# A change to a kernel

A Trainium2 kernel in Tile. Each change is traced through the code before it is run; then its result is given, and at the end why.

## The inputs

From the reference program:

~~~python
D_MODEL = 1024
BATCH = 1
SEQ = 256
DEPTH = 1
DEC_BATCH = 8
DEC_SEQ = 8
PAST_LEN = 2048
PAGE_SIZE = 128
D_FF = 2816
D_INNER = 2 * D_MODEL
M_HEADDIM = 64
M_HEADS = D_INNER // M_HEADDIM
M_GROUPS = 4
M_HPG = M_HEADS // M_GROUPS
D_STATE = 128
D_CONV = 4
CONV_DIM = D_INNER + 2 * M_GROUPS * D_STATE
SSD_CHUNK = 128
HEAD_DIM = 64
Q_HEADS = D_MODEL // HEAD_DIM
KV_HEADS = 4
Q_PER_KV = Q_HEADS // KV_HEADS
D_ATTN = Q_HEADS * HEAD_DIM
CMP_BLOCK = 32
CMP_HIDDEN = 2 * HEAD_DIM
SEL_BLOCK = 64
SEL_TOPK = 16
WINDOW = 512
Q_BLOCK = 16
NUM_BUCKETS = 32
MAX_DISTANCE = 2048
EPS = 1e-6
PROJ_SIZES = (D_INNER, CONV_DIM, M_HEADS, D_ATTN, 6 * KV_HEADS * HEAD_DIM, 3 * Q_HEADS, 2 * D_MODEL)
D_PROJ = sum(PROJ_SIZES)
kernel_name = 'hybrid_ssd_nsa_macaron_step'
~~~

The reference program's inputs, by name, type and shape:

~~~text
x_prompt: float32 [1, 256, 1024]
x_sample: float32 [8, 8, 1024]
cache_kv: float32 [1, 160, 128, 4, 4, 64]
cache_win: float32 [1, 8, 512, 2, 4, 64]
state_ssm: float32 [1, 8, 32, 64, 128]
state_conv: float32 [1, 8, 3, 3072]
page_table: int32 [8, 16]
rel_bias: float32 [32, 16]
ffn1_norm: float32 [1, 1024]
ffn1_w_in: float32 [1, 1024, 5632]
ffn1_w_out: float32 [1, 2816, 1024]
mix_norm: float32 [1, 1024]
w_in_proj: float32 [1, 1024, 9808]
conv_w: float32 [1, 4, 3072]
conv_b: float32 [1, 3072]
dt_bias: float32 [1, 32]
a_log: float32 [1, 32]
d_skip: float32 [1, 32]
ssm_norm: float32 [1, 2048]
qk_norm: float32 [1, 4, 64]
cmp_pe: float32 [1, 2, 32, 64]
cmp_w1: float32 [1, 2, 32, 64, 128]
cmp_w2: float32 [1, 2, 128, 64]
w_branch_ssm: float32 [1, 2048, 1024]
w_branch_attn: float32 [1, 1024, 1024]
w_out: float32 [1, 1024, 1024]
ffn2_norm: float32 [1, 1024]
ffn2_w_in: float32 [1, 1024, 5632]
ffn2_w_out: float32 [1, 2816, 1024]
~~~

## The kernel

This version passes the check below. Parts that the changes do not touch are left out, as marked.

~~~python
from contextlib import ExitStack
import numpy as np
import concourse.bass as bass
import concourse.tile as tile
from concourse import mybir
from concourse.bass import ds
from concourse._compat import with_exitstack
F32 = mybir.dt.float32
F32R = mybir.dt.float32r
BF16 = mybir.dt.bfloat16
I32 = mybir.dt.int32
AF = mybir.ActivationFunctionType
# ... lines 13 to 18 left out
NB = 8
T = 8
NT = LP + NB * T
# ... lines 22 to 45 left out
def constants():
# ... lines 47 to 56 left out
    for h2 in range(2):
        for hp in range(2):
            for g in range(4):
                for br in range(3):
                    gp[3 * _qh(h2, hp, g) + br, hp, (h2 * 4 + g) * 3 + br] = 1
                for t in range(8):
                    r = ((h2 * 2 + hp) * 4 + g) * 8 + t
                    for br in range(3):
                        gs[3 * _qh(h2, hp, g) + br, br, r] = 1
# ... lines 66 to 86 left out
    um = np.concatenate([(i[None, :] > i[:, None]).astype(np.float32).ravel(), (12.5 - i).astype(np.float32)])
    return c, oh, np.tile(um, (128, 1))
PROJ_Q, PROJ_X, PROJ_Z, PROJ_M = 0, 21, 45, 61
MG = 12
# ... lines 91 to 97 stand in the diff
    def __init__(self):
        self.q, self.credit, self.rate, self.later = [], 0.0, 1.0, []
    def add(self, *gens):
        self.q += gens
# ... lines 102 to 106 left out
    def step(self):
        for _ in range(len(self.q)):
# ... lines 109 to 128 left out
def chain(*gens):
    for x in gens:
        yield from x
def both(*gens):
    gens = list(gens)
    while gens:
        busy = False
        for x in list(gens):
            r = next(x, StopIteration)
            if r is StopIteration:
                gens.remove(x)
            elif r is not IDLE:
                busy = True
                yield
        if gens and not busy:
            yield IDLE
def wait(n):
    for _ in range(n):
        yield
@with_exitstack
def step_kernel(ctx, tc, I, O):
    nc = tc.nc
    pe, v, a, g, sp = nc.tensor, nc.vector, nc.scalar, nc.gpsimd, nc.sync
    ctx.enter_context(tc.manual_schedule())
    S = Sched()
    cp = ctx.enter_context(tc.tile_pool(name="cp", bufs=1))
    hp_ = ctx.enter_context(tc.tile_pool(name="hp", bufs=1))
    wp = ctx.enter_context(tc.tile_pool(name="wp", bufs=2))
    tp = ctx.enter_context(tc.tile_pool(name="tp", bufs=2))
    ps = ctx.enter_context(tc.tile_pool(name="ps", bufs=2, space=PSUM))
    dp = ctx.enter_context(tc.tile_pool(name="dp", bufs=1, space=DRAM))
    def bank(tag, shape=(128, 512)):
        bufs = dict(pd=3, sc=2, pt=2, po=1)[tag]
        t = ps.tile([128, 512], F32, tag=tag, bufs=bufs, name=f"ps_{tag}")[: shape[0], : int(np.prod(shape[1:]))]
        if len(shape) == 3:
            t = t.rearrange("p (a b) -> p a b", a=shape[1])
        elif len(shape) == 4:
            t = t.rearrange("p (a b c) -> p a b c", a=shape[1], b=shape[2])
        return t
    par = cp.tile([128, P_END], F32, name="par")
    con = cp.tile([128, C_KEEP], F32, name="con")
    pt = cp.tile([1, 128], I32, name="pt")
# ... lines 171 to 175 left out
    ident = C("id")
# ... lines 177 to 179 left out
    def gcopy(out, src):
        g.tensor_scalar(out, src, 1.0, 0.0, op0=ALU.mult, op1=ALU.add)
    def flat(t):
        return t.rearrange("p a b -> p (a b)")
    def rsqrt(out, src, scale, shape, pool, tag, tmp=None):
        if tmp is None:
            x = pool.tile(shape, F32, tag=tag + "x", name=tag + "x", bufs=1)
            t = pool.tile(shape, F32, tag=tag + "t", name=tag + "t", bufs=1)
        else:
            x, t = tmp
        v.tensor_scalar(x, src, scale, EPS, op0=ALU.mult, op1=ALU.add)
        v.tensor_scalar(t.bitcast(I32), x.bitcast(I32), 1, None, op0=ALU.logical_shift_right)
        v.tensor_scalar(out.bitcast(I32), t.bitcast(I32), -1, 0x5F3759DF, op0=ALU.mult, op1=ALU.add)
        for _ in range(3):
            v.tensor_tensor(t, out, out, op=ALU.mult)
            v.scalar_tensor_tensor(t, t, -0.5, x, op0=ALU.mult, op1=ALU.mult)
            v.scalar_tensor_tensor(out, t, 1.5, out, op0=ALU.add, op1=ALU.mult)
# ... lines 197 to 223 left out
    st = dict(load=0, split=0, raw={}, hl={})
# ... lines 225 to 229 left out
            r = wp.tile([128, 1024], F32, tag="raw", bufs=NRAW, name="wraw")
# ... lines 231 to 246 left out
            v.tensor_tensor(l[:, :n], st["raw"].pop(i)[:, :n], st["hl"][i][0][:, :n], op=ALU.subtract)
# ... lines 248 to 270 left out
    class Squares:
        def __init__(self, n, delay=0):
            self.n, self.i, self.delay = n, 0, delay
        def square(self, x):
            if self.i == 0:
                self.acc = self.last = tp.tile([128, NT], F32, tag="sqa", bufs=1, name="sqa")
            else:
                self.last = tp.tile([128, NT], F32, tag="sq", name="sq")
# ... lines 279 to 283 left out
        def add(self, x):
            self.square(x)
            self.gather(g)
            if self.i == self.n:
                S.defer(self.delay, self.sums)
# ... lines 289 to 302 left out
        def roots(self, rs, scale=1.0 / D):
# ... lines 304 to 317 left out
    def norm_scale(sq, pool):
        rsb = pool.tile([128, NT], F32, name="rsb")
        rs = tp.tile([128, 3], F32, tag="nrs", bufs=1, name="nrs")
        def spread():
            bc = bank("pt", (128, NT))
# ... lines 323 to 327 left out
    def norm_apply(x, sq, gcol, hh, hl, fill=0):
        S.flush()
        for _ in range(fill):
            S.step()
        rs = tp.tile([128, 3], F32, tag="nrs", bufs=1, name="nrs")
        sq.roots(rs)
        bc = bank("pd", (128, NT))
        spread_rows(bc, rs)
        for _ in range(fill):
            S.step()
        last = None
        for k in range(9):
# ... lines 340 to 345 left out
            last = h
# ... lines 347 to 388 left out
    fp = f1.enter_context(tc.tile_pool(name="fp", bufs=1))
    x = fp.tile([128, 8, NT], F32, tag="x", name="x")
    warm = bank("po", (128, 128))
    for _ in range(12):
# ... lines 393 to 401 left out
    kcv = hp_.tile([128, 8 * NT], F32, tag="OT", name="kcv")
# ... lines 403 to 408 left out
    held, LAG = [], 1
    raws, parts, w1q, loaded = {}, {}, [None] * 4, []
# ... lines 411 to 438 left out
        parts[s, q] = [h]
# ... lines 440 to 470 left out
    def cmp_stream():
# ... lines 472 to 479 left out
        yield from wait(4)
# ... lines 481 to 486 left out
        oht = fp.tile([NBK + 1, TL - 2048], F32, tag="hid", bufs=1, name="oht")
# ... lines 488 to 490 left out
        yield from wait(2)
        for _ in range(4):
# ... lines 493 to 515 left out
        for s in range(NS):
            c, b = divmod(s, NB)
            ph = bank("sc", (128, 256))
            for q in range(4):
# ... lines 520 to 522 left out
                if nxt[0] < NS:
                    if (nxt[0], 1, 7) not in loaded:
# ... lines 525 to 527 left out
                        yield from wait(8)
# ... lines 529 to 546 left out
                if q == 3:
                    hid = fp.tile([128, 4, 16, 4], F32, tag="hid", bufs=1, name="hid")
# ... lines 549 to 568 left out
    def cmp_keys():
        rsqrt(krs, kss, 1.0 / 64, [128, NB, 2], cp, "kr")
        qr = par[:, P_QR : P_QR + 64]
        kr = kraw.rearrange("p b a d -> p (b a) d")
        yield
        for q in range(2):
            h = slice(8 * q, 8 * q + 8)
            v.tensor_tensor(kr[:, h], kr[:, h], flat(krs)[:, h].unsqueeze(2).to_broadcast([128, 8, 64]), op=ALU.mult)
            v.tensor_tensor(kr[:, h], kr[:, h], qr.unsqueeze(1).to_broadcast([128, 8, 64]), op=ALU.mult)
            yield
        yield from wait(4)
        for q in range(2):
            p = bank("sc")
            for i in range(4):
                pe.transpose(p[:, 128 * i : 128 * i + 128], kT[:, 4 * q + i, :], ident)
            a.copy(flat(kT[:, 4 * q : 4 * q + 4, :]), p)
            yield
# ... lines 586 to 604 left out
    S.rate = RATE[0]
# ... lines 606 to 611 left out
    hl = hp_.tile([128, 8, NT], F32R, tag="hl", name="hl")
    norm_apply(x, sq, P_NM, hh, hl, 3)
    S.drain()
    sp.dma_start(xsp, x)
    f1.close()
    at = ExitStack()
    ap_ = at.enter_context(tc.tile_pool(name="ap", bufs=1))
# ... lines 619 to 631 left out
    gcopy(idb, ident[:32, :32])
    cst = ExitStack()
    cvs = cst.enter_context(tc.tile_pool(name="cvs", bufs=1))
    a1 = ExitStack()
    pp = a1.enter_context(tc.tile_pool(name="pp", bufs=1))
    qn = pp.tile([128, 8, NT], F32, name="qn")
# ... lines 638 to 641 left out
    kTp = pp.tile([128, 2, 8], F32, name="kTp")
    vcp = pp.tile([8, 4, 64], F32, name="vcp")
    gtp = pp.tile([128, 4, 24], F32, name="gtp")
# ... lines 645 to 654 stand in the diff
        sp.dma_start(w1b[:, c], I["w1c"][:, c])
    tr0 = trev[0:16, :]
    def load_bias(dst, k0, n, step=1):
# ... lines 658 to 665 stand in the diff
        for h2 in range(2):
            for hp in range(2):
                src = bass.AP(tensor=tr0.tensor, offset=tr0.offset + (h2 * 8 + hp * 4) * TL + DC - 255,
                              ap=[[1, 64], [TL, 4], [1, 256]])
                sp.dma_start(pbr[64 * hp : 64 * hp + 64, 4 * h2 : 4 * h2 + 4, :], src)
        flip = st["blob"][:, 4600:4728]
        sp.dma_start(flip, I["con"][:, C_KEEP : C_KEEP + 128])
        load_bias(tb, PAST, 8)
        load_bias(cb, 31, 64, 32)
        yield from wait(8)
        for q in range(4):
            p = bank("sc")
# ... lines 678 to 702 stand in the diff
                j = P_QN + (2 if i < 10 else 3)
                kr2 = kraw2[:, i - 8, :]
                v.scalar_tensor_tensor(kr2, kr2, par[:, j : j + 1], bc, op0=ALU.mult, op1=ALU.mult)
# ... lines 706 to 711 stand in the diff
                src = qn[r, 4 * h2 : 4 * h2 + 4, 256:].rearrange("p g (b t) -> p b g t", b=NB)
                gcopy(qbs[r, :, h2, 32 * hp : 32 * hp + 32].rearrange("p b (g t) -> p b g t", g=4), src)
        yield
    def gates_rows():
        gc = st["blob"][:48, 0:432]
        sp.dma_start(gc, I["con"][0:48, _C["gs"][0] : C_END])
        yield from wait(4)
        p = bank("pt", (128, 192))
# ... lines 720 to 726 stand in the diff
        yield
        p = bank("pt", (128, 96))
        for qc in range(4):
            for hp in range(2):
                pe.matmul(p[64 * hp : 64 * hp + 64, 24 * qc : 24 * qc + 24], gsg[:, 64 * qc : 64 * qc + 64],
                          gc[:, 384 + 24 * hp : 408 + 24 * hp], start=True, stop=True)
        v.tensor_copy(flat(gtp), p)
        yield
    R = slice(64, 96)
    def decays():
        X, u, s, s2, q = (st["blob"][R, 3000 + NT * i : 3000 + NT * (i + 1)] for i in range(5))
# ... lines 738 to 740 left out
        yield from wait(2)
# ... lines 742 to 752 left out
            if k % 2:
                yield
        v.scalar_tensor_tensor(q, q, 1.0, s, op0=ALU.add, op1=ALU.mult)
# ... lines 756 to 762 stand in the diff
        keep = st["blob"][R, 4728:5048]
        v.memset(keep, 1.0)
        for z in (keep[:, 0:256:128], keep[:, 256::8]):
# ... lines 766 to 768 left out
        for lo, hi in ((0, 128), (128, 256)):
            v.tensor_scalar(te[:, lo:hi], cs[:, lo:hi], cs[:, hi - 1 : hi], -1.0, op0=ALU.subtract, op1=ALU.mult)
        c3 = cs[:, 256:].rearrange("p (b t) -> p b t", b=NB)
        v.tensor_tensor(te[:, 256:].rearrange("p (b t) -> p b t", b=NB), c3[:, :, 7:8].to_broadcast([32, NB, 8]), c3,
                        op=ALU.subtract)
        yield from wait(3)
# ... lines 775 to 777 left out
        sp.dma_start(ascr[0], cs)
        sp.dma_start(ascr[1], ec)
        yield from wait(4)
        p = bank("pt", (128, 2, 3, 32))
        p2 = bank("pt", (128, 4, 32))
        for j, s_ in enumerate((y, cs, te)):
            for c in range(2):
                pe.transpose(p[:, c, j, :], s_[:, 128 * c : 128 * c + 128], ident[R, 64:96])
            twice(p2[:, j, :], s_[:, 256:], ident[R, 64:96])
        twice(p2[:, 3, :], ec[:, 256:], ident[R, 64:96])
        v.tensor_copy(tk.rearrange("p a b c -> p (a b c)"), p.rearrange("p a b c -> p (a b c)"))
        v.tensor_copy(flat(tks), flat(p2))
        g.memset(er, 0.0)
        yield from wait(2)
        for b in range(NB):
# ... lines 793 to 799 stand in the diff
                        last[R].unsqueeze(1).to_broadcast([32, 32, 10]), op=ALU.mult)
        yield from wait(2)
        p = bank("sc", (128, NT))
        pe.matmul(p, ones[R, :], flat(ex[R]), start=True, stop=True, tile_position=(64, 0))
        v.tensor_copy(flat(cdb), p)
        yield
    def values_tok():
        for t in range(2):
            pv = bank("pt")
            for i in range(4):
# ... lines 810 to 831 stand in the diff
        for br in range(2):
            v.tensor_tensor(s[:, br], p4[:, :, br], tb.unsqueeze(1).to_broadcast([128, NB, 8]), op=ALU.add)
            v.reduce_max(mtl[:, :, br, 0], s[:, br], axis=AX.X)
            v.tensor_tensor(s[:, br], s[:, br], mtl[:, :, br, 0:1].to_broadcast([128, NB, 8]), op=ALU.subtract)
        a.activation(s.rearrange("p r b k -> p (r b k)"), s.rearrange("p r b k -> p (r b k)"), AF.Exp)
        for br in range(2):
            v.reduce_sum(mtl[:, :, br, 1], s[:, br], axis=AX.X)
# ... lines 839 to 848 stand in the diff
        po = [bank("sc"), bank("pt")]
        for b in range(NB):
            for br in range(2):
                r = slice(64 * br, 64 * br + 64)
                for c in range(4):
                    pe.matmul(po[br][32 * c : 32 * c + 32, 64 * b : 64 * b + 64], pm[r, b, 32 * c : 32 * c + 32],
                              vst[r, 64 * c : 64 * c + 64], start=True, stop=True, tile_position=(64 * br, 32 * c))
        for br in range(2):
            a.copy(otl[:, :, br, :], po[br].rearrange("p (b d) -> p b d", b=NB))
# ... lines 858 to 874 stand in the diff
            v.scalar_tensor_tensor(flat(hid), th, 1.0, y, op0=ALU.add, op1=ALU.mult)
            yield from wait(2)
            p = bank("pt", (8, 256))
            for h in range(4):
                w = P_W2 + 64 * c
# ... lines 880 to 890 stand in the diff
        p = bank("pt")
        for h2 in range(2):
            pe.transpose(p[:, 8 * h2 : 8 * h2 + 8], flat(kr[:, 2 * h2 : 2 * h2 + 2, :]), ident[:8, :8])
# ... lines 894 to 908 stand in the diff
        v.reduce_max(m, s, axis=AX.X)
        v.tensor_tensor(s, s, mb_, op=ALU.subtract)
        a.activation(s, s, AF.Exp)
# ... lines 912 to 916 left out
        yield from wait(4)
        im = bank("pt", (128, 128))
# ... lines 919 to 921 left out
        ic = pq.tile([128, 2, 32, 2], F32, name="ic")
        v.tensor_copy(ic.rearrange("p a b c -> p (a b c)"), im)
        ib = pq.tile([128, 2, 32], F32, name="ib")
# ... lines 925 to 931 stand in the diff
            v.tensor_tensor(U[j], sj, si, op=ALU.is_gt)
            g.tensor_tensor(U[j], U[j], um, op=ALU.mult)
        yield from wait(4)
        cs = pq.tile([128, 2, 30], F32, name="rkc")
        for j in range(2):
            v.reduce_sum(rk[:, j, :], U[j], axis=AX.X)
            v.reduce_sum(cs[:, j, :], U[j].rearrange("p i j -> p j i"), axis=AX.X)
            yield from wait(2)
# ... lines 940 to 952 stand in the diff
        yield from wait(6)
        for j in range(2):
            mp = bank("sc", (32, 512))
# ... lines 956 to 976 stand in the diff
        st_.close()
        yield
    prs = [cvs.tile([128, 347], F32, name=f"pr{i}") for i in range(2)]
# ... lines 980 to 982 left out
    sp.dma_start(scv, I["sconv"])
    v.tensor_scalar(cwh, par[:, P_CW : P_CW + 120], 0.5, None, op0=ALU.mult)
    for t in prs:
        g.memset(t[:, 0:3], 0.0)
    def conv_unit(n, i, p):
        pr = prs[n % 2]
        ps_ = pr[:, 259:347].rearrange("p (b k) -> p b k", b=NB)
        gcopy(ps_[:, :, 0:3], scv[:, i])
        a.copy(pr[:, 3:259], p[:, 0:256])
        a.copy(ps_[:, :, 3:11], p[:, 256:320].rearrange("p (b t) -> p b t", b=NB))
        gcopy(ncv[:, i, 0:3], pr[:, 256:259])
        gcopy(ncv[:, i, 3:27].rearrange("p (b k) -> p b k", b=NB), ps_[:, :, 8:11])
        o = cvs.tile([128, 344], F32, tag="cvo", bufs=2, name="cvo")
        th = cvs.tile([128, 344], F32, tag="cvt", bufs=2, name="cvt")
        w = lambda k: cwh[:, 4 * i + k : 4 * i + k + 1]
        g.tensor_scalar(o, pr[:, 0:344], w(0), cwh[:, 96 + i : 97 + i], op0=ALU.mult, op1=ALU.add)
        def taps():
            for k in range(1, 4):
                v.scalar_tensor_tensor(o, pr[:, k : k + 344], w(k), o, op0=ALU.mult, op1=ALU.add)
            a.activation(th, o, AF.Tanh)
        def gate():
            v.scalar_tensor_tensor(xbc[:, i, 0:256], th[:, 0:256], 1.0, o[:, 0:256], op0=ALU.add, op1=ALU.mult)
            oS = o[:, 256:344].rearrange("p (b k) -> p b k", b=NB)
            tS = th[:, 256:344].rearrange("p (b k) -> p b k", b=NB)
            v.scalar_tensor_tensor(xbc[:, i, 256:].rearrange("p (b t) -> p b t", b=NB), tS[:, :, 3:11], 1.0,
                                   oS[:, :, 3:11], op0=ALU.add, op1=ALU.mult)
        S.defer(2, taps)
        S.defer(4, gate)
    def prompt_attn():
        a0.close()
        pr_stack = ExitStack()
        pl = pr_stack.enter_context(tc.tile_pool(name="pr", bufs=1))
# ... lines 1015 to 1023 left out
        def cmp_a(qc):
# ... lines 1025 to 1028 left out
            sc = pl.tile([128, 8, 8], F32, tag="psc", name="psc")
# ... lines 1030 to 1040 left out
            gq = gtp[:, qc].rearrange("p (u r) -> p u r", r=3)
# ... lines 1042 to 1044 left out
        def cmp_b(qc, q):
            nb, sc = 2 * (qc + 1), pend["c"]
# ... lines 1047 to 1050 left out
        def scores(i):
            qc, u = divmod(i, 8)
            nk, k0 = 64 * (qc + 1), 192 - 64 * qc
# ... lines 1054 to 1056 left out
            m = pl.tile([128, 4], F32, tag="pm", bufs=5, name="pm")
# ... lines 1058 to 1064 left out
        def norm(i):
            qc, u = divmod(i, 8)
            nk = 64 * (qc + 1)
            P, m = pend["s", i]
            v.reciprocal(m[:, 2:4], m[:, 2:4])
            for br in range(2):
                o = 3 * u + 1 + br
                g.tensor_scalar(P[:, br, :nk], P[:, br, :nk], m[:, 2 + br : 3 + br], gtp[:, qc, o : o + 1], op0=ALU.mult,
                                op1=ALU.mult)
        def transposes(i):
            qc = i // 8
            nk = 64 * (qc + 1)
            P = pend.pop(("s", i))[0]
            tps = bank("pt")
            pT = pl.tile([128, 4, 128], F32, tag="pT", bufs=2, name="pT")
            for k in range((nk + 127) // 128):
                n = min(128, nk - 128 * k)
                for br in range(2):
                    o = (k * 2 + br) * 128
                    pe.transpose(tps[:n, o : o + 128], P[:, br, 128 * k : 128 * k + n], ident)
            for k in range((nk + 127) // 128):
                n = min(128, nk - 128 * k)
                a.copy(flat(pT[:n, 2 * k : 2 * k + 2, :]), tps[:n, 256 * k : 256 * k + 256])
            pend["t", i] = pT
        def values(i):
            qc, u = divmod(i, 8)
            nk, h2, nb = 64 * (qc + 1), u // 4, 2 * (qc + 1)
            nt = (nk + 127) // 128
            pT = pend.pop(("t", i))
            if u == 0:
                pend["po"] = bank("po", (128, 8, 64))
            po = pend["po"]
            for hp in range(2):
                h = slice(64 * hp, 64 * hp + 64)
                for br in range(2):
                    o = 128 * h2 + 64 * hp
                    for k in range(nt):
                        n = min(128, nk - 128 * k)
                        pe.matmul(po[h, u, :], vtp[:n, k, br, o : o + 64], pT[:n, 2 * k + br, h], start=br + k == 0,
# ... lines 1104 to 1110 stand in the diff
        yield from wait(4)
        cmp_b(0, 0)
        cmp_b(0, 1)
        for i in range(3):
# ... lines 1115 to 1120 left out
        for i in range(32):
            qc, u = divmod(i, 8)
# ... lines 1123 to 1130 left out
            if qc < 3:
                if u == 1:
                    build(qc + 1)
                elif u == 2:
                    cmp_a(qc + 1)
                elif u == 4:
                    cmp_b(qc + 1, 0)
# ... lines 1138 to 1143 stand in the diff
        ready["prompt"] = True
    def sample_attn():
        sk = ExitStack()
        pl = sk.enter_context(tc.tile_pool(name="sl", bufs=1))
        bias = pl.tile([128, PAST], F32, name="bias")
        load_bias(bias, 0, PAST)
        wb = pl.tile([128, 8], F32, name="wb")
        sp.dma_start(wb, I["wm"])
        v.tensor_tensor(wb, wb, bias[:, 1536:1544], op=ALU.add)
        KV, pend = {}, {}
# ... lines 1154 to 1160 stand in the diff
            b, u = divmod(i, 5)
            t = KV[i] = ring[i % len(ring)]
            if u == 4:
                sp.dma_start(t, I["cwin"][b].rearrange("p (t f) -> p t f", t=4))
# ... lines 1165 to 1173 stand in the diff
                ms = pl.tile([128, 16], F32, tag="ms", bufs=3, name="ms")
                pend["mx", b] = ms[:, 0:8], ms[:, 8:16]
            mx, sm = pend["mx", b]
            p = bank("sc")
# ... lines 1178 to 1180 left out
            if u < 4:
                pe.matmul(p, msk[:, b, :], idb[:, 8 * u : 8 * u + 8].unsqueeze(2).to_broadcast([32, 8, 64]), start=False,
# ... lines 1183 to 1194 left out
        def transposes(i):
            P = pend.pop(("s", i))
            tps = bank("pt")
            for j in range(4):
                pe.transpose(tps[:, 128 * j : 128 * j + 128], P[:, 128 * j : 128 * j + 128], ident)
            pT = pl.tile([128, 4, 128], F32, tag="sT", bufs=2, name="sT")
            a.copy(flat(pT), tps)
            pend["t", i] = pT
        def values(i):
            b, u = divmod(i, 5)
            pT, V = pend.pop(("t", i)), KV.pop(i)
            if u == 0:
                pend["o"] = bank("po", (128, 5, 64))
            po = pend["o"]
# ... lines 1209 to 1252 left out
        yield from wait(10)
# ... lines 1254 to 1274 left out
        yield from wait(4)
# ... lines 1276 to 1281 left out
        v.tensor_copy(st["OT"][:, :, 256:].rearrange("p u (b t) -> p b u t", b=NB),
                      p.rearrange("p (b u t) -> p b u t", b=NB, u=8))
# ... lines 1284 to 1286 left out
    def ssd():
        s3 = ExitStack()
        sx = s3.enter_context(tc.tile_pool(name="sx", bufs=1))
# ... lines 1290 to 1313 left out
        def stage_a(i):
# ... lines 1315 to 1321 left out
            cb = sx.tile([128, 128], F32, tag="cbt", bufs=2, name="cbt")
# ... lines 1323 to 1344 left out
        def parts(i):
            if i >= 12 or items[i][1] < 2:
                return
            xdt, xde, (bs, bt) = pend["x", i]
            xh = sx.tile([128, 512], F32R, tag="xh", bufs=1, name="xh")
            xl = sx.tile([64, 512], F32R, tag="xl", bufs=1, name="xl")
            a.copy(xh, xde)
            v.tensor_tensor(bs[64:128], bt[64:128], bs[64:128], op=ALU.subtract)
            bz = sx.tile([128, NB, 128], F32R, tag="bz", bufs=1, name="bz")
            g.tensor_tensor(bz, bs.unsqueeze(1).to_broadcast([128, NB, 128]),
                            C("rm").unsqueeze(2).to_broadcast([128, NB, 128]), op=ALU.mult)
            pend["x", i] = xdt, (xh, xl), bz
            pend["lo"] = xl, xde[:64], xh[:64]
        def weigh(i):
            if i >= 12:
                return
            n, cb, ab = info(items[i][1])[0], pend.pop(("cb", i)), pend["ab", i]
# ... lines 1362 to 1389 left out
        def state(i):
# ... lines 1391 to 1394 left out
            if c == 0:
                St = sx.tile([128, 512], F32, tag="St", bufs=2, name="St")
                a.copy(St, p)
                pend["S"] = St
            else:
                St = pend.pop("S")
                s3_ = St.rearrange("p (h d) -> p h d", d=64)
                v.tensor_tensor(s3_, s3_, cdb[:, 8 * q : 8 * q + 8, 1:2].to_broadcast([128, 8, 64]), op=ALU.mult)
                v.tensor_tensor(St, St, p, op=ALU.add)
                pend["out"] = O["ssmP"][:, 512 * q : 512 * q + 512], St
        def load_h(j):
            if j < 32:
                q, b = divmod(j, 8)
                t = sx.tile([128, 512], F32, tag="h0", bufs=NH, name="h0")
                sp.dma_start(t, I["ssm"][b, :, 512 * q : 512 * q + 512])
                pend["h", j] = t
        def load_ecb(q):
            ecb = sx.tile([128, 4, 128], F32, tag="ecb", bufs=1, name="ecb")
            for xx in range(2):
                src = bass.AP(tensor=e0.tensor, offset=e0.offset + (8 * q + xx) * NT + 128,
                              ap=[[0, 64], [2 * NT, 4], [1, 128]])
                sp.dma_start(ecb[64 * xx : 64 * xx + 64], src)
            pend["ecb"] = ecb
        def fill_cz(q):
            for half in range(2):
                gcopy(cz[:, 4 * half : 4 * half + 4, 8 * half : 8 * half + 8],
                      xbc[:, 20 + q, 256 + 32 * half : 288 + 32 * half].rearrange("p (b t) -> p b t", t=T))
        def store():
            if "out" in pend:
                sp.dma_start(*pend.pop("out"))
        def carried(q, i):
            xdt, xde, bt = pend.pop(("x", i))
# ... lines 1427 to 1434 stand in the diff
                h3 = h0.rearrange("p (h d) -> p h d", d=64)
                g.tensor_tensor(h3, h3, cdb[:, 8 * q : 8 * q + 8, 2 + b : 3 + b].to_broadcast([128, 8, 64]), op=ALU.mult)
                p = bank("sc")
# ... lines 1438 to 1446 left out
            v.tensor_tensor(ys.rearrange("p (h d) -> p h d", d=64), py.rearrange("p (h d) -> p h d", d=64),
                            er[:, 8 * q : 8 * q + 8].unsqueeze(2).to_broadcast([128, 8, 64]), op=ALU.mult)
            yield from wait(2)
            p = bank("pt")
            for k in range(4):
                pe.transpose(p[:, 128 * k : 128 * k + 128], ys[:, 128 * k : 128 * k + 128], ident)
            yoff = sx.tile([128, 4, 64], F32, tag="yoff", bufs=1, name="yoff")
            p5 = p.rearrange("p (k r x) -> p k r x", k=4, r=4)
            for half in range(2):
                a.copy(yoff[:, :, 32 * half : 32 * half + 32].rearrange("p k (r t) -> p k r t", r=4),
# ... lines 1457 to 1460 left out
        g.memset(cz, 0.0)
        for i in range(3):
            load_ab(i)
# ... lines 1464 to 1470 stand in the diff
        decay(1)
        weigh(0)
        for i in range(12):
# ... lines 1474 to 1478 left out
            if c == 0:
                fill_cz(q)
            if c == 2:
# ... lines 1482 to 1493 stand in the diff
            if "lo" in pend:
                v.tensor_tensor(*pend.pop("lo"), op=ALU.subtract)
            store()
# ... lines 1497 to 1505 stand in the diff
            yield IDLE
    ssq = bank("po", (24, NT))
    def pace(i):
        S.rate = RATE[i]
        yield IDLE
# ... lines 1511 to 1521 stand in the diff
    v.tensor_scalar(gsg, gsg, 0.5, 0.5, op0=ALU.mult, op1=ALU.add)
    v.tensor_scalar(dtv[R], p[R], par[R, P_DTB : P_DTB + 1], None, op0=ALU.add)
    ready["gates"] = True
    for i in range(12):
# ... lines 1526 to 1529 left out
        a.copy(qn[:, i, :] if i < 8 else kraw2[:, i - 8, :], p)
        o = _C["sq"][0] + 22 - 2 * i
        S.defer(3, lambda i=i, o=o, s=s: pe.matmul(ssq, con[:, o : o + 24], s, start=i == 0, stop=i == 11))
    for i in range(4):
        p = bank("pd", (128, NT))
        dense(wproj[17 + i], hh, hl, p)
        if i == 0:
            S.flush()
            ready["qk"] = True
        c, h2 = divmod(i, 2)
        kv = tp.tile([128, NT], F32, tag="hf", name="kvf")
        a.copy(kv, p)
        sp.dma_start(O["kvT"][:, 8 + i, :], kv)
        for hp in range(2):
            for r in range(2):
                gcopy(cmpP[64 * r : 64 * r + 64, c, h2, hp, :], kv[64 * hp : 64 * hp + 64, r:256:2])
        if h2:
            ready["c", c] = True
    for i in range(4):
        p = bank("pd", (128, NT))
        dense(wproj[13 + i], hh, hl, p)
        a.copy(vr[:, i, :], p)
    sp.dma_start(O["kvT"][:, 4:8, :], vr)
    ready["v"] = True
# ... lines 1554 to 1576 left out
    def group_norm(q, sq):
        rs = tp.tile([128, 3], F32, tag="grs", bufs=1, name="grs")
        def apply():
            bc = bank("pt", (128, NT))
# ... lines 1581 to 1586 left out
    def z_unit(i, p, sq):
        th = tp.tile([128, NT], F32, tag="sg", name="zth")
        y = xbc[:, i, :]
        a.activation(th, p, AF.Tanh, scale=0.5)
# ... lines 1591 to 1607 left out
    S.drain()
# ... lines 1609 to 1612 left out
    OT = st["OT"]
# ... lines 1614 to 1624 left out
    S.rate = RATE[6]
# ... lines 1626 to 1630 left out
    S.drain()
# ... lines 1632 to 1666 left out
def _proj_cols():
    z0, x0, dt0, q0, kv0, g0, m0 = 0, 2048, 5120, 5152, 6176, 7712, 7760
# ... lines 1669 to 1674 left out
    for h2 in range(2):
# ... lines 1676 to 1678 left out
        for h2 in range(2):
# ... lines 1680 to 1685 left out
        for h2 in range(2):
# ... lines 1687 to 1691 left out
def _layout(inp):
# ... lines 1693 to 1698 left out
    wp = f["w_in_proj"][0]
    wp = np.concatenate([wp, np.zeros((D, 1), np.float32)], 1)
# ... lines 1701 to 1710 left out
    cache = np.empty((npool, 128, 1024), np.float32)
# ... lines 1712 to 1736 left out
    par[:, P_QN : P_QN + 4] = np.tile(f["qk_norm"][0].T, (2, 1))
# ... lines 1738 to 1754 left out
        for h2 in range(2):
# ... lines 1756 to 1770 left out
def kernel(**inputs):
# ... lines 1772 to 1775 left out
    I = {k[3:]: nc.dram_tensor(k, x.shape, mybir.dt.from_np(x.dtype), kind="ExternalInput").ap() for k, x in arrays.items()}
# ... lines 1777 to 1781 left out
~~~

## The check

Each version is built for the chip and then run in the instruction-level simulator with its race detector on. The run must end, and the outputs must be finite and agree with the reference within bounds. A version can fail by a data race, a semaphore race, a deadlock, NaN or inf, wrong values, a read of memory that it has not written, or a refusal by the build. The simulator fills memory that was never written with NaN and refuses most reads of bytes that still belong to an earlier tile. Tile gives a tile its slot at its first write; tiles of one tag take their slots in the order in which the code first writes them, while other ready work may be reordered; a deadlock over slots is found when the kernel is built.

## Change 1, to the kernel above

~~~diff
--- before.py
+++ after.py
@@ -91,7 +91,6 @@
 XBC_RUN = [i for q in range(4) for i in (4 * q, 4 * q + 1, 4 * q + 2, 4 * q + 3, 16 + q, 20 + q)]
 PROJ_RUN = [12] + list(range(12)) + [17, 18, 19, 20, 13, 14, 15, 16] + [PROJ_X + i for i in XBC_RUN] + [PROJ_M + i for i in range(MG)] + [PROJ_Z + i for i in range(16)] + [PROJ_M + i for i in range(MG, 16)]
 POOL = (0, 1, 0, 1, 0, 1, 0, 1)
-CG = 2
 RATE = (0.56, 1.0, 1.0, 1.0, 1.1, 1.1, 1.0)
 IDLE = "idle"
 class Sched:
@@ -645,10 +644,16 @@
     w1t = hp_.tile([128, 5120], F32, tag="Ax", name="w1t")
     w1b = w1t[:, 0:4096].rearrange("p (c j f) -> p c j f", c=2, j=16)
     cmpP = w1t[:, 4096:5120].rearrange("p (c a b i) -> p c a b i", c=2, a=2, b=2)
+    q0 = ExitStack()
+    pq = q0.enter_context(tc.tile_pool(name="pq", bufs=1))
+    tb = pq.tile([128, 8], F32, name="tb")
+    cb = pq.tile([128, 64], F32, name="cb")
+    vst = pq.tile([128, 256], F32, name="vst")
+    ksm = pq.tile([128, 4, 64], F32, name="ksm")
     a0 = ExitStack()
-    pq = a0.enter_context(tc.tile_pool(name="pq", bufs=1))
-    kraw2 = pq.tile([128, 4, NT], F32, name="kraw2")
-    vr = pq.tile([128, 4, NT], F32, name="vr")
+    pa = a0.enter_context(tc.tile_pool(name="pa", bufs=1))
+    kraw2 = pa.tile([128, 4, NT], F32, name="kraw2")
+    vr = pa.tile([128, 4, NT], F32, name="vr")
     def bl(o, m, n):
         return st["blob"][:, o : o + m * n].rearrange("p (a b) -> p a b", a=m)
     for c in range(2):
@@ -658,8 +663,6 @@
         for t in range(T):
             src = bass.AP(tensor=tr0.tensor, offset=tr0.offset + 7 - t + k0, ap=[[TL, 16], [step, n]])
             sp.dma_start(dst[t :: T, :], src)
-    tb = pq.tile([128, 8], F32, name="tb")
-    cb = pq.tile([128, 64], F32, name="cb")
     def prompt_bias():
         st["blob"] = hp_.tile([128, 5120], F32, tag="Az", name="blob")
         pbr = bl(0, 8, 256)
@@ -678,25 +681,20 @@
             pe.matmul(p, flip, flat(pbr[:, 2 * q : 2 * q + 2, :]), start=True, stop=True)
             a.mul(flat(pb[:, 2 * q : 2 * q + 2, :]), p, -1.0)
             yield
+    def selector():
+        st["sel"] = st["blob"][:24, 2048:3584]
+        gcopy(st["sel"].rearrange("p (j d) -> p j d", d=64), ident[:24, :24].unsqueeze(2).to_broadcast([24, 24, 64]))
+        yield
     def qk_norm(ssq):
-        rs = pq.tile([24, NT], F32, name="qrs")
+        rs = st["blob"][:24, 1664 : 1664 + NT]
         tmp = [tp.tile([128, NT], F32, tag="sg", name="qrx")[:24] for _ in range(2)]
-        rsqrt(rs, ssq, 1.0 / 64, [24, NT], pq, "qr", tmp)
-        gq = pq.tile([128, 1], F32, name="gq")
+        rsqrt(rs, ssq, 1.0 / 64, [24, NT], pa, "qr", tmp)
+        gq = pa.tile([128, 1], F32, name="gq")
         v.tensor_scalar(gq, par[:, P_QN : P_QN + 1], 0.125, None, op0=ALU.mult)
-        r2 = pq.tile([56, NT], F32R, tag="vst", name="qr2")
-        i2 = pq.tile([56, 24, 64], F32R, name="qi2")
-        v.tensor_copy(r2.rearrange("p (a b) -> p a b", b=64), ident[0:56, 64:128].unsqueeze(1).to_broadcast([56, NT // 64, 64]))
-        gcopy(i2, ident[0:56, 64:88].unsqueeze(2).to_broadcast([56, 24, 64]))
-        for r in (0, 32):
-            gcopy(i2[r : r + 24], ident[0:24, 0:24].unsqueeze(2).to_broadcast([24, 24, 64]))
-        yield from wait(4)
-        a.copy(r2[0:24], rs)
-        v.tensor_tensor(r2[32:56], rs, r2[0:24], op=ALU.subtract)
-        yield from wait(4)
+        yield from wait(6)
         for i in range(12):
             bc = bank("sc", (128, NT))
-            pe.matmul(bc, flat(i2[:, 2 * i : 2 * i + 2, :]), r2, start=True, stop=True)
+            pe.matmul(bc, st["sel"][:, 128 * i : 128 * i + 128], rs, start=True, stop=True)
             if i < 8:
                 v.scalar_tensor_tensor(qn[:, i, :], qn[:, i, :], gq, bc, op0=ALU.mult, op1=ALU.mult)
             else:
@@ -706,6 +704,7 @@
                 gcopy(knp[:, (i - 8) // 2, i % 2, :], kr2[:, :256])
             yield
         sp.dma_start(O["kvT"][:, 0:4, :], kraw2)
+        gcopy(ksm, kraw2[:, :, 256:])
         for h2 in range(2):
             for hp in range(2):
                 r = slice(64 * hp, 64 * hp + 64)
@@ -720,7 +719,7 @@
         for br in range(3):
             pe.matmul(p[:, 64 * br : 64 * br + 64], gc[:, 128 * br : 128 * br + 128], gsg[:, 256:],
                       start=True, stop=True)
-        t = pq.tile([128, 24, 8], F32, tag="gtt", name="gtt")
+        t = bl(1472, 24, 8)
         v.tensor_tensor(t, p.rearrange("p (a t) -> p a t", t=8), C("tm").unsqueeze(1).to_broadcast([128, 24, 8]),
                         op=ALU.mult)
         v.reduce_sum(flat(gts), t, axis=AX.X)
@@ -756,7 +755,7 @@
         v.tensor_scalar(y, y, 0.0, None, op0=ALU.max)
         v.scalar_tensor_tensor(y, q, 2.0, y, op0=ALU.mult, op1=ALU.add)
         yield
-        ea = pq.tile([128, 1], F32, name="ea")
+        ea = pa.tile([128, 1], F32, name="ea")
         a.activation(ea[R], par[R, P_AL : P_AL + 1], AF.Exp)
         dA, cs, ec, te = X, u, s, s2
         v.tensor_scalar(dA, y, ea[R], -1.0, op0=ALU.mult, op1=ALU.mult)
@@ -793,7 +792,7 @@
             o = 32 * (b % 4) + 8 * (b // 4)
             sp.dma_start(er[o : o + 8, :], tks[8 * b : 8 * b + 8, 3, :])
         ex = st["blob"][:, 3000 + 4 * NT : 3000 + 5 * NT].rearrange("p (a b) -> p a b", a=32)
-        last = pq.tile([128, 10], F32, name="clast")
+        last = pa.tile([128, 10], F32, name="clast")
         v.tensor_copy(last[R, 0:2], ec[:, 127:256:128])
         v.tensor_copy(last[R, 2:10], ec[:, 263:320:8])
         v.tensor_tensor(ex[R], ident[R, 64:96].unsqueeze(2).to_broadcast([32, 32, 10]),
@@ -810,22 +809,21 @@
                 pe.transpose(pv[:, 128 * i : 128 * i + 128], vr[:, i, 128 * t : 128 * t + 128], ident)
             a.copy(flat(vtp[:, t]), pv)
             yield
-    def new_keys():
-        vst = pq.tile([128, 256], F32, tag="vst", name="vst")
         pv = bank("pt", (128, 256))
         for br in range(2):
             for h2 in range(2):
                 pe.matmul(pv[64 * br : 64 * br + 64, 128 * h2 : 128 * h2 + 128], vr[:, 2 * br + h2, 256:], ident,
                           start=True, stop=True)
-        v.tensor_copy(vst, pv)
-        yield
+        a.copy(vst, pv)
+        yield
+    def new_keys():
         p = bank("sc", (128, NB * 2 * 8))
         for b in range(NB):
             for br in range(2):
                 o = (b * 2 + br) * 8
                 for h2 in range(2):
                     pe.matmul(p[64 * h2 : 64 * h2 + 64, o : o + 8], qbs[:, b, h2, :],
-                              kraw2[:, 2 * br + h2, 256 + 8 * b : 264 + 8 * b], start=True, stop=True)
+                              ksm[:, 2 * br + h2, 8 * b : 8 * b + 8], start=True, stop=True)
         s = pq.tile([128, 2, NB, 8], F32, name="ts")
         sv = s.rearrange("p r b k -> p b r k")
         p4 = p.rearrange("p (b r k) -> p b r k", b=NB, r=2)
@@ -839,10 +837,10 @@
         yield from wait(3)
         p = bank("sc", (128, 128))
         pe.transpose(p, s.rearrange("p r b k -> p (r b k)"), ident)
-        pT = pq.tile([128, 128], F32, tag="gtt", name="tpT")
+        pT = pq.tile([128, 128], F32, name="tpT")
         v.tensor_copy(pT, p)
         yield
-        pm = bl(2760, NB, 128)
+        pm = bl(4096, NB, 128)
         g.tensor_tensor(pm, pT.unsqueeze(1).to_broadcast([128, NB, 128]), C("rm").unsqueeze(2).to_broadcast([128, NB, 128]),
                         op=ALU.mult)
         yield from wait(5)
@@ -858,17 +856,17 @@
         ready["nk"] = True
         yield
     def prompt_cmp():
-        kr = pq.tile([8, 4, 64], F32, name="pkr")
         for c in range(2):
             yield from until(("c", c))
             yield from wait(2)
+            kr = st["blob"][:8, 4096:4352].rearrange("p (a d) -> p a d", a=4)
             ph = bank("sc", (128, 32))
             for j in range(16):
                 rhs = cmpP[:, c].rearrange("p a b (n j) -> p (a b) n j", j=16)[:, :, :, j]
                 pe.matmul(ph, w1b[:, c, j, :], rhs, start=j == 0, stop=j == 15)
-            hid = pq.tile([128, 4, 8], F32, tag="phid", bufs=2, name="phid")
-            y = pq.tile([128, 32], F32, tag="sy", name="sy")
-            th = pq.tile([128, 32], F32, tag="sth", name="sth")
+            hid = pa.tile([128, 4, 8], F32, tag="phid", bufs=2, name="phid")
+            y = pa.tile([128, 32], F32, tag="sy", name="sy")
+            th = pa.tile([128, 32], F32, tag="sth", name="sth")
             ready["w1t"] = c == 1
             v.tensor_scalar(y, ph, pew[:, c : c + 1], None, op0=ALU.add)
             a.activation(th, y, AF.Tanh, scale=0.5)
@@ -880,11 +878,11 @@
                 pe.matmul(p[:, 64 * h : 64 * h + 64], hid[:, h, :], par[:, w : w + 64], start=True, stop=True)
             v.tensor_scalar(flat(vcp if c else kr), p, 0.5, None, op0=ALU.mult)
         ks = tp.tile([128, NT], F32, tag="sq", name="pks")[:8, 0:256].rearrange("p (a d) -> p a d", a=4)
-        s = pq.tile([8, 4], F32, name="pss")
-        rs = pq.tile([8, 4], F32, name="prs")
+        s = pa.tile([8, 4], F32, name="pss")
+        rs = pa.tile([8, 4], F32, name="prs")
         v.tensor_tensor(ks, kr, kr, op=ALU.mult)
         v.reduce_sum(s, ks, axis=AX.X)
-        rsqrt(rs, s, 1.0 / 64, [8, 4], pq, "pcr")
+        rsqrt(rs, s, 1.0 / 64, [8, 4], pa, "pcr")
         v.tensor_tensor(kr, kr, rs.unsqueeze(2).to_broadcast([8, 4, 64]), op=ALU.mult)
         v.tensor_tensor(kr, kr, par[:8, P_QR : P_QR + 64].unsqueeze(1).to_broadcast([8, 4, 64]), op=ALU.mult)
         yield from wait(4)
@@ -894,15 +892,15 @@
         v.tensor_copy(flat(kTp), p[:, 0:16])
         yield
     def cmp_sample():
-        um, s, px = bl(0, 30, 30), bl(3784, NB, 64), bl(2760, NB, 128)
-        lim = st["blob"][:, 900:930]
-        sp.dma_start(st["blob"][:, 0:930], I["um"])
+        um, px = bl(4096, 30, 30), bl(4096, NB, 128)
+        s = pq.tile([128, NB, 64], F32, name="cs_")
+        lim = st["blob"][:, 4996:5026]
+        sp.dma_start(st["blob"][:, 4096:5026], I["um"])
         sc = bank("sc")
         for b in range(NB):
             for h2 in range(2):
                 pe.matmul(sc[64 * h2 : 64 * h2 + 64, 64 * b : 64 * b + 64], qbs[:, b, h2, :],
                           kT[:, b, 64 * h2 : 64 * h2 + 64], start=True, stop=True)
-        yield
         m = pq.tile([128, NB], F32, name="cm")
         mb_ = m.unsqueeze(2).to_broadcast([128, NB, 64])
         v.tensor_tensor(s, sc.rearrange("p (b n) -> p b n", b=NB), cb.unsqueeze(1).to_broadcast([128, NB, 64]), op=ALU.add)
@@ -925,7 +923,7 @@
         v.tensor_tensor(ib, ic[:, :, :, 0], ic[:, :, :, 1], op=ALU.add)
         yield
         rk = pq.tile([128, 2, 30], F32, name="rk")
-        U = [bl(960, 30, 30), bl(1860, 30, 30)]
+        U = [pq.tile([128, 30, 30], BF16, tag="U", bufs=2, name="U") for _ in range(2)]
         for j in range(2):
             sj = ib[:, j, 1:31].unsqueeze(1).to_broadcast([128, 30, 30])
             si = ib[:, j, 1:31].unsqueeze(2).to_broadcast([128, 30, 30])
@@ -940,13 +938,12 @@
         v.tensor_tensor(rk, rk, cs, op=ALU.subtract)
         v.tensor_tensor(rk, rk, lim.unsqueeze(1).to_broadcast([128, 2, 30]), op=ALU.is_lt)
         v.tensor_scalar(rk, rk, BIG, -BIG, op0=ALU.mult, op1=ALU.add)
-        mb = st["blob"][:, 4296:4552].rearrange("p (r j k) -> p r j k", r=4, j=2)
+        mb = pq.tile([128, 4, 2, 32], F32, name="mb")
         v.memset(mb, 0.0)
         for r in range(4):
             v.tensor_copy(mb[32 * r : 32 * r + 32, r, :, 1:31], rk[32 * r : 32 * r + 32])
         yield
         v.tensor_tensor(s, s, gts[:, 0, :].unsqueeze(2).to_broadcast([128, NB, 64]), op=ALU.mult)
-        yield from until("nk")
         g.memset(px, 0.0)
         gcopy(px[0:64, :, 0:64], s[0:64])
         gcopy(px[64:128, :, 64:128], s[64:128])
@@ -956,21 +953,21 @@
             for r in range(4):
                 pe.matmul(mp[:, 128 * r : 128 * r + 128], mb[:, r, j, :], C("ex"), start=True, stop=True)
             v.tensor_copy(flat(msk[:, 4 * j : 4 * j + 4, :]), mp)
-        oc = bank("sc")
-        pT = [bl(0, 4, 128), bl(512, 4, 128)]
+            yield
+        pT = [pq.tile([128, 4, 128], F32, tag="U", bufs=2, name="cpT") for _ in range(2)]
         for q in range(2):
             tps = bank("pt")
             for i in range(4):
                 pe.transpose(tps[:, 128 * i : 128 * i + 128], px[:, 4 * q + i, :], ident)
             a.copy(flat(pT[q]), tps)
-        yield from wait(2)
+            yield
+        yield
+        oc = bank("sc")
         for b in range(NB):
             for c in range(4):
                 hp = c % 2
                 pe.matmul(oc[32 * c : 32 * c + 32, 64 * b : 64 * b + 64], pT[b // 4][:, b % 4, 32 * c : 32 * c + 32],
                           vc[:, b, 64 * hp : 64 * hp + 64], start=True, stop=True)
-            if b % 4 == 3:
-                yield
         v.tensor_copy(flat(ocs), oc)
         yield
     def close(st_):
@@ -1104,7 +1101,7 @@
                                   stop=False)
                 pe.matmul(po[h, u, :], vcp[:nb, 2 * h2 + hp, :], pcT[qc % 2][:nb, u, h], start=False, stop=True)
             if u == 7:
-                a.copy(st["OT"][:, :, 64 * qc : 64 * qc + 64], po)
+                a.copy(qn[:, :, 64 * qc : 64 * qc + 64], po)
         build(0)
         yield from wait(2)
         cmp_a(0)
@@ -1138,6 +1135,10 @@
                     cmp_b(qc + 1, 1)
             yield
         pr_stack.close()
+        yield from until("prep")
+        st["OT"] = hp_.tile([128, 8, NT], F32, tag="OT", name="OT")
+        g.tensor_copy(st["OT"][:, :, 0:256], qn[:, :, 0:256])
+        q0.close()
         a1.close()
         yield from until("conv")
         cst.close()
@@ -1154,7 +1155,6 @@
         NCH = 5 * NB
         ring = [pl.tile([128, 4, 512], F32, name=f"KV{i}") for i in range(5)]
         ring.append(flat(xbc[:, 16:24, :])[:, 0:2048].rearrange("p (t f) -> p t f", t=4))
-        KVS = ()
         def load_kv(i):
             if i >= NCH:
                 return
@@ -1165,9 +1165,8 @@
                 return
             for j in range(4):
                 q = 16 * b + 4 * u + j
-                e = sp if j in KVS else g
-                r = e.value_load(pt[0:1, q : q + 1], min_val=0, max_val=159)
-                e.dma_start(t[:, j, :], I["cache"][ds(r, 1), :, 512:1024].rearrange("o p f -> p (o f)"))
+                r = g.value_load(pt[0:1, q : q + 1], min_val=0, max_val=159)
+                g.dma_start(t[:, j, :], I["cache"][ds(r, 1), :, 512:1024].rearrange("o p f -> p (o f)"))
         def scores(i):
             b, u = divmod(i, 5)
             if u == 0:
@@ -1427,8 +1426,8 @@
             py = bank("po")
             for b in range(NB):
                 j = 8 * q + b
-                if b % CG == 0:
-                    for x_ in range(CG):
+                if b % 2 == 0:
+                    for x_ in range(2):
                         r = 32 * ((b + x_) % 4)
                         pe.matmul(py[r : r + 32, :], cz[:, b + x_, :], pend["h", j + x_], start=b + x_ < 4, stop=b + x_ >= 4)
                 h0 = pend.pop(("h", j))
@@ -1464,7 +1463,7 @@
         for j in range(AHEAD):
             load_h(j)
         load_ecb(0)
-        yield from wait(2)
+        yield from wait(6)
         decay(0)
         stage_a(0)
         yield
@@ -1482,12 +1481,12 @@
                 yield from carried(q, i)
                 if q < 3:
                     load_ecb(q + 1)
+            parts(i + 1)
             stage_b(i)
             weigh(i + 1)
             yield
             if c < 2:
                 state(i)
-            parts(i + 1)
             decay(i + 2)
             if c < 2:
                 yield
@@ -1497,9 +1496,8 @@
         ready["ssd"] = True
         s3.close()
     def attention():
-        st["OT"] = hp_.tile([128, 8, NT], F32, tag="OT", name="OT")
         yield from chain(pace(3), prompt_attn(), pace(4), ssd(), pace(5), sample_attn())
-    ready = {("c", 0): False, ("c", 1): False, "w1t": False, "side": False}
+    ready = {"qn": False, "prep": False, ("c", 0): False, ("c", 1): False, "w1t": False, "side": False}
     ready.update(qk=False, gates=False, v=False, conv=False, prompt=False, nk=False, ssd=False)
     def until(name):
         while not ready[name]:
@@ -1511,11 +1509,10 @@
     def done(name):
         ready[name] = True
         yield IDLE
-    early = chain(cmp_keys(), prompt_bias(), until("gates"), both(gates_rows(), decays()))
-    prep = both(cmp_sample(), chain(until("v"), new_keys()))
+    early = chain(cmp_keys(), prompt_bias(), selector(), until("gates"), both(gates_rows(), decays()))
     S.rate = RATE[1]
-    S.add(chain(early, until("qk"), pace(2), qk_norm(ssq), prep, until("side"), attention()),
-          chain(prompt_cmp(), until("v"), values_tok(), done("side")))
+    S.add(chain(early, until("qk"), pace(2), qk_norm(ssq), done("qn"), until("side"), attention()),
+          chain(prompt_cmp(), until("v"), values_tok(), done("side"), until("qn"), new_keys(), cmp_sample(), done("prep")))
     p = bank("pd", (128, NT))
     dense(wproj[12], hh, hl, p)
     a.activation(gsg, p[0:48], AF.Tanh, scale=0.5)
~~~

### Trace

1. Hunks in order.
 - `CG` goes and becomes the literal 2.
 - Pool `pq` (stack `q0`) gets `tb, cb, vst, ksm`. A new pool `pa` (stack `a0`) above it gets `kraw2, vr` and small scratch.
 - `selector()` builds `sel` in blob rows 0..23, columns 2048..3583.
 - `qk_norm` uses one F32 matmul, with `rs` in blob columns 1664..1983.
 - `ksm` copies the sample columns of `kraw2`.
 - The `t` scratch of `gates_rows` moves to blob 1472..1663; `ea` and `last` move to `pa`.
 - `vst` is filled at the end of `values_tok`.
 - `pm`, `px` and `um` move to blob 4096 and up; the `kr` of `prompt_cmp` to rows 0..7, columns 4096..4351.
 - In `cmp_sample`, `s, U, mb, pT` become `pq` tiles, `U` in BF16; yields move.
 - Prompt output goes into `qn`, then to `OT` after `prep`.
 - `parts(i + 1)` moves up, `wait(2)` becomes `wait(6)`, `KVS` goes, and the chains are rewired.

2. Selector arithmetic. `sel` is 24·64 = 1536 columns, and 2048 + 1536 = 3584. Column 64j+d holds `ident[k, j]`, so the slice `128 * i : 128 * i + 128` covers j = 2i and 2i+1: i=0 gives rows 0 and 1 of `rs`, i=5 rows 10 and 11, i=11 rows 22 and 23. Operands are [24,128] and [24,320], both F32 starting at partition 0; the output is 1280 bytes, inside one 2 KiB bank. The removed `r2`/`i2` split was a high-plus-low form of the same product. Values agree.

3. Is `st["blob"]` bound before its new readers? `selector()` follows `prompt_bias()` in `early`. `prompt_cmp` sits in the other chain and reads it after `until(("c", c))`. That flag is set only after the gates projection, twelve q/k projections and two more; `early` needs `cmp_keys` (about ten printed yields) before `prompt_bias` binds the name. The stepping lines are left out, so the margin is not counted; no printed line puts the flag first.

4. Blob overlaps while both chains run. `pbr` is 0..2047, `flip` 4600..4727, `gc` rows 0..47 columns 0..431, `t` 1472..1663, `rs` 1664..1983. `decays` works in rows 64..95 from column 3000, which shares columns with `sel` and `kr` but not partitions. `t` and `rs` overwrite `pbr` columns only after the flip matmuls have read them in program order, and Tile orders that pair. `pm` covers 4096..5119 and starts after `until("qn")`, when `early` has ended; `kr` was transposed earlier in the same chain. These are disjoint or tracked.

5. `um` at 4096..4995, `lim` at 4996..5025 and `px` at 4096..5119 share bytes. `g.memset(px, 0.0)` comes after `U[j]` has been multiplied by `um` and after `rk` was compared with `lim`. The `um` DMA follows the matmuls that read `pm`. Because `cmp_sample()` now comes after `new_keys()` in one chain, the removed `until("nk")` no longer guards anything.

6. `a0.close()` at the start of `prompt_attn` frees `pa`. Does anything later read `kraw2` or `vr`? `new_keys` now reads `ksm[:, 2 * br + h2, 8 * b : 8 * b + 8]` (b=0: 0..7, b=3: 24..31, b=7: 56..63 of 64) and `vst`. `ksm` is written in `qk_norm` before `done("qn")`, `vst` in `values_tok` before `done("side")`. `attention()` waits for `side` and follows `qk_norm`, so every `pa` user is traced before the close. Each close, of pa, prompt pool, pq, pp and cvs in turn, takes the pool opened last among those still open.

7. Prompt output into `qn`. `values(8·qc+7)` writes `qn[:, :, 64 * qc : 64 * qc + 64]`. For qc=0 this is columns 0..63, after `scores(0..7)` and `cmp_a(0)`; `cmp_a(1)` uses the next block. For qc=3 it is 192..255; the sample queries at 256 and up went to `qbs` before. `po` is [128,8,64], the same partition and head order as `qn` and `OT`. The `scores` body is partly left out, but its index arithmetic treats one qc at a time. No query is lost on the printed lines.

8. `OT` shares its tag with `kcv`, whose `kT` and `vc` views `cmp_sample` reads. `OT` is first written by `g.tensor_copy` after `until("prep")`, so every `kcv` reader precedes it. The copy reads `qn` from SBUF, legal for GpSimd, and comes before `a1.close()`. Can `prep` fail to come? Its chain waits only on `v`, `c` and `qn`, none of which depends on attention. No cycle.

9. PSUM slots. `sc` and `pt` have two slots each, and two generators now interleave. A tile held over a yield could block the other's write while its own read is queued behind. In `new_keys` each bank is written and evacuated before a yield. In `cmp_sample` the yield after the score matmuls is removed, `oc` moves below the transposes, and its inner yield is gone. `mp` and `tps` are copied out before their yields. Lines 919 to 921 are left out. The prompt functions are plain functions, so only `po` lives over yields, and the new stream does not take `po`. The slot hazard closes there.

10. BF16 `U` holds 0/1 from `is_gt`, multiplied by a 0/1 mask, hence exact; both reductions write F32 tiles `rk` and `cs`. The tag is at most 2048 bytes per slot, two slots; `cpT` takes them after the reductions' reads.

11. Space. `pq` now stays under the prompt pool with roughly 12 KiB (`U` 4096, `cs_` 2048, `vst`, `ksm` and `mb` 1024 each, the rest small), while `qi2` (6144) and other scratch go. The prompt pool is mostly left out, so no total can be formed.

12. `parts(i + 1)` before `stage_b(i)`: it acts only when chunk i+1 has index 2, and reads `pend["x", i+1]`. `weigh(i + 1)` already needed `stage_a(i+1)`'s results at nearly this place, so that stage lies in the left-out loop head. `xh, xl, bz` (one slot each) were last used by the previous `carried`, traced earlier; `lo` is still popped at the loop's end. `KVS = ()` always chose `g`, so that edit is neutral; so is `CG`.

13. Weighing. No printed line yields a fault. The riskiest new access is `cmp_sample` reading `kT`/`vc` and blob while prompt attention runs; `yield from until("prep")` before the `OT` tile closes the first, and the move to columns from 4096 up fits the second. What remains open is SBUF space under the prompt pool and unseen users of the blob's slot. The forecast is a pass.

Verdict before the run: it passes the check (chance of passing: 72 in 100).

### Result

The version passed the check.

## Why change 1 passed

A near version deadlocked:

~~~text
DeadlockException: Deadlock detected!
Tile ps_po_8851 (needed by I-8852, InstMatmult from kernel.py::1100) is waiting for a slot of tag 'po' of pool 'ps' (bufs=1); all of that tag's slots are held by ps_po_8236.
Tile wraw_8839 (needed by I-8840, InstDMACopy from kernel.py::230) is waiting for a slot of tag 'raw' of pool 'wp' (bufs=2); all of that tag's slots are held by wraw_8691, wraw_8771.
Tile OT_7775 (needed by I-8789, InstTensorCopy from kernel.py::1104) is waiting for a slot of tag 'OT' (without tag= or offset=, a tile's tag is its name) of pool 'hp' (bufs=1); all of that tag's slots are held by kcv_110.
[cut]
~~~

From that version to this one:

~~~diff
--- before.py
+++ after.py
@@ -1102,5 +1102,5 @@
                 pe.matmul(po[h, u, :], vcp[:nb, 2 * h2 + hp, :], pcT[qc % 2][:nb, u, h], start=False, stop=True)
             if u == 7:
-                a.copy(st["OT"][:, :, 64 * qc : 64 * qc + 64], po)
+                a.copy(qn[:, :, 64 * qc : 64 * qc + 64], po)
         build(0)
         yield from wait(2)
@@ -1137,4 +1137,6 @@
         pr_stack.close()
         yield from until("prep")
+        st["OT"] = hp_.tile([128, 8, NT], F32, tag="OT", name="OT")
+        g.tensor_copy(st["OT"][:, :, 0:256], qn[:, :, 0:256])
         q0.close()
         a1.close()
@@ -1495,5 +1497,4 @@
         s3.close()
     def attention():
-        st["OT"] = hp_.tile([128, 8, NT], F32, tag="OT", name="OT")
         yield from chain(pace(3), prompt_attn(), pace(4), ssd(), pace(5), sample_attn())
     ready = {"qn": False, "prep": False, ("c", 0): False, ("c", 1): False, "w1t": False, "side": False}
~~~

The easiest break was the `OT` tile, which shares a one-slot tag with `kcv`. `kT` and `vc`, taken here as views of `kcv` because their definitions are left out, are read by `cmp_sample`, which now runs in the other chain beside `prompt_attn`.

In the near version, `a.copy(st["OT"][:, :, 64 * qc : 64 * qc + 64], po)` was the first write of `OT`, inside the prompt loop. The message says that `OT_7775`, needed by I-8789, waits for the slot of `kcv_110`. It also says that I-8852, a prompt matmul, waits for `po`, held by `ps_po_8236`.

The likely cycle is this. The copy that would free `po` waits for `kcv`. `kcv` is freed only after the `vc` matmuls of `cmp_sample`, which stand behind the stopped PE matmul and need `a.copy(flat(pT[q]), tps)` behind the stopped copy on ScalarE. The `wraw_8839` wait is likely a consequence.

This version evacuates `po` into `qn`, which has its own tile. It writes `OT` only after `yield from until("prep")`, where every `kcv` reader has already been traced. The rule comes from the stated Tile behaviour, the message and `tc.manual_schedule()`: a slot is taken at the first write, and where each engine's order is fixed as written, a write must not wait for a release that needs work queued behind it.

On a chip. No chip run of this version is shown, and a pass in the simulator leaves that open.

The trace in hindsight. The forecast was right. Step 8 decided it: it names the shared tag, the `kcv` readers and the write placed after `prep`. Step 7 adds that `qn` may take the prompt output.

Recounted: the printed `pq` tiles come to 11808 bytes per partition, matching "roughly 12 KiB"; `U` needs 1800 bytes and `cpT` 2048 per slot.

The pass settles the open doubts on SBUF space, on the blob's other users and on when `st["blob"]` is bound. Steps 3, 7, 9 and 12 rested partly on left-out lines. Step 8 did not say how an earlier write would stop the PE and ScalarE queues.

To carry over. Under `tc.manual_schedule()`, when work that reads a one-slot tile is moved into a stream beside its successor, check that the successor's first write is traced after the last of those reads, above all where that write is a PSUM evacuation.
